# A change to a kernel

A Trainium2 kernel in Tile. Each change is traced through the code before it is run; then its result is given, and at the end why.

## The inputs

From the reference program:

~~~python
D_MODEL = 1024
BATCH = 1
SEQ = 512
DEPTH = 2
DA_HEADS = 4
DA_QK_DIM = 64
DA_V_DIM = 2 * DA_QK_DIM
DA_WIDTH = DA_HEADS * DA_V_DIM
Q_BLOCK = 128
HG_HEADS = 4
HG_K = 128
HG_V = 128
HG_KW = HG_HEADS * HG_K
HG_WIDTH = HG_HEADS * HG_V
HG_CHUNK = 64
SG_GROUPS = 8
SG_CHUNK = 128
SG_WIDTH = D_MODEL
SG_GROUP_DIM = SG_WIDTH // SG_GROUPS
REL_BUCKETS = 32
REL_MAX_DIST = 128
D_FF = -(-8 * D_MODEL // (3 * 256)) * 256
N_EVEN = (DEPTH + 1) // 2
N_ODD = DEPTH // 2
EVEN_SPLITS = (DA_WIDTH, DA_WIDTH, DA_WIDTH, HG_KW, HG_KW, HG_KW, HG_WIDTH, HG_WIDTH)
EVEN_IN = sum(EVEN_SPLITS)
ODD_IN = 2 * SG_WIDTH
EPS = 1e-6
kernel_name = 'hybrid_diffattn_hgrn2_sgu_encoder'
_drawn_inputs = setup_inputs
def setup_inputs(seed: int = 0) -> dict:
    key = jax.random.key(seed)
    ks = jax.random.split(key, 22)
    def nrm(k, shape, scale):
        return jax.random.normal(k, shape, jnp.float32) * scale
    return {
        'x': nrm(ks[0], (BATCH, SEQ, D_MODEL), 1.0),
        'rel_bias': nrm(ks[1], (REL_BUCKETS, DA_HEADS), 0.5),
        'norm_mix': 1.0 + nrm(ks[2], (DEPTH, D_MODEL), 0.02),
        'norm_ffn': 1.0 + nrm(ks[3], (DEPTH, D_MODEL), 0.02),
        'norm_final': 1.0 + nrm(ks[4], (D_MODEL,), 0.02),
        'w_in_even': nrm(ks[5], (N_EVEN, D_MODEL, EVEN_IN), D_MODEL ** -0.5),
        'w_out_even': nrm(ks[6], (N_EVEN, DA_WIDTH + HG_WIDTH, D_MODEL), (DA_WIDTH + HG_WIDTH) ** -0.5),
        'lambda_q1': nrm(ks[7], (N_EVEN, DA_QK_DIM), 0.1),
        'lambda_k1': nrm(ks[8], (N_EVEN, DA_QK_DIM), 0.1),
        'lambda_q2': nrm(ks[9], (N_EVEN, DA_QK_DIM), 0.1),
        'lambda_k2': nrm(ks[10], (N_EVEN, DA_QK_DIM), 0.1),
        'da_subln': 1.0 + nrm(ks[11], (N_EVEN, DA_V_DIM), 0.02),
        'hg_lb_fwd': nrm(ks[12], (N_EVEN, HG_KW), 0.1),
        'hg_lb_bwd': nrm(ks[13], (N_EVEN, HG_KW), 0.1),
        'hg_norm': 1.0 + nrm(ks[14], (N_EVEN, HG_V), 0.02),
        'w_in_odd': nrm(ks[15], (N_ODD, D_MODEL, ODD_IN), D_MODEL ** -0.5),
        'sg_norm': 1.0 + nrm(ks[16], (N_ODD, SG_WIDTH), 0.02),
        'sg_w': nrm(ks[17], (N_ODD, SG_GROUPS, SG_CHUNK, SG_CHUNK), SG_CHUNK ** -0.5),
        'sg_b': 1.0 + nrm(ks[18], (N_ODD, SG_GROUPS, SG_CHUNK), 0.1),
        'w_out_odd': nrm(ks[19], (N_ODD, SG_WIDTH, D_MODEL), SG_WIDTH ** -0.5),
        'w_ffn_in': nrm(ks[20], (DEPTH, D_MODEL, 2 * D_FF), D_MODEL ** -0.5),
        'w_ffn_out': nrm(ks[21], (DEPTH, D_FF, D_MODEL), D_FF ** -0.5),
    }
def setup_inputs(seed=0):
    import zlib
    import numpy as np
    out = dict(_drawn_inputs(seed))
    spreads = {}
    factors = {'norm_ffn': 3.325,
     'norm_final': 23.544,
     'lambda_q2': 6.661,
     'lambda_k2': 8.0,
     'da_subln': 4.415,
     'hg_norm': 6.483,
     'sg_norm': 106.75,
     'lambda_q1': 64.0,
     'lambda_k1': 64.0,
     'sg_b': 21.487}
    for name, (base, spread) in spreads.items():
        noise = np.random.default_rng([zlib.crc32(name.encode()), seed]).standard_normal(out[name].shape)
        drawn = base * np.exp(spread * noise) if base else spread * noise
        out[name] = __import__('jax').numpy.asarray(drawn.astype(out[name].dtype))
    for name, factor in factors.items():
        out[name] = (out[name] * factor).astype(out[name].dtype)
    return out
~~~

## The kernel

This version passes the check below. Lines that stand in the diff are not repeated here, as marked.

~~~python
# ... lines 1 to 3 stand in the diff
from concourse import mybir
from concourse.masks import make_identity
from concourse._compat import with_exitstack
F32 = mybir.dt.float32
F32R = mybir.dt.float32r
U8 = mybir.dt.uint8
AF = mybir.ActivationFunctionType
ALU = mybir.AluOpType
P = 128
S = 512
D = 1024
KC = D // P
NF = 2816 // P
# ... lines 17 to 23 stand in the diff
    tc: tile.TileContext,
    xT: bass.AP,
    we: bass.AP,
    wev: bass.AP,
    woe: bass.AP,
    wo: bass.AP,
    wov: bass.AP,
    woo: bass.AP,
    wfi: bass.AP,
    wfo: bass.AP,
    cols: bass.AP,
    lams: bass.AP,
    rel_bias: bass.AP,
    sgn: bass.AP,
    sgw: bass.AP,
    sgb: bass.AP,
    onehot: bass.AP,
    masks: bass.AP,
    out: bass.AP,
):
# ... lines 44 to 51 stand in the diff
    aux = ctx.enter_context(tc.tile_pool(name="aux", bufs=4, space=bass.MemoryType.PSUM))
# ... lines 53 to 58 stand in the diff
        return sp.tile(list(shape), dt, name=name)
    def pacc(name):
        return acc.tile([P, S], F32, tag="acc", name=name)
    def paux(name):
        return aux.tile([P, S], F32, tag="aux", name=name)
    def f32(ap):
# ... lines 65 to 72 stand in the diff
    plan += [wev[0, i] for i in range(4)]
# ... lines 74 to 92 stand in the diff
        src = plan[i]
        n = src.shape[-1]
        state["next"] += 1
        raw = wp.tile([P, D], F32, tag="raw", name=f"raw{i}")
        nc.sync.dma_start(raw[:, :n], src)
        hi = wp.tile([P, D], F32R, tag="whi", name=f"whi{i}")
        lo = wp.tile([P, D], F32R, tag="wlo", name=f"wlo{i}")
        A.copy(hi[:, :n], raw[:, :n])
        V.tensor_tensor(lo[:, :n], raw[:, :n], f32(hi)[:, :n], ALU.subtract)
        ready.append((hi, lo))
# ... lines 103 to 151 stand in the diff
                dg[:, i].rearrange("p (b c) -> p b c", b=NB),
                ident.rearrange("p (b c) -> p b c", b=1).broadcast_to([P, NB, P]),
# ... lines 154 to 167 stand in the diff
            xp = big(f"x_{self.name}{k}", F32R)
            A.activation(xp[:, 0], h, AF.Copy, scale=g)
            V.scalar_tensor_tensor(out=xp[:, 1], in0=h, scalar=g, in1=f32(xp)[:, 0],
                                   op0=ALU.mult, op1=ALU.subtract)
            self.xs.append(xp)
            self.square(h)
# ... lines 174 to 189 stand in the diff
    make_identity(nc, ident)
    ones = cst.tile([P, 1], F32, name="ones")
    G.memset(ones, 1.0)
    mhalf = cst.tile([P, NB], F32, name="mhalf")
# ... lines 194 to 208 stand in the diff
    G.tensor_copy(maskt, maskf)
    lb = cst.tile([P, 8], F32, name="lb")
    om = cst.tile([P, 8], F32, name="om")
    lraw = colt[:, 42:50]
    le = small("le", (P, 8))
    V.tensor_tensor(le, lraw, lraw, ALU.subtract)
    A.activation(le, le, AF.Exp)
    lr = small("lr", (P, 8))
    V.reciprocal(lr, le)
    V.tensor_tensor(le, le, lr, ALU.mult)
    V.tensor_tensor(lb, le, le, ALU.subtract)
    V.tensor_scalar(om, lb, -1.0, 1.0, ALU.mult, ALU.add)
    lt = tmp("lt", shape=(P, 256))
    nc.sync.dma_start(lt, lams.partition_broadcast(P))
    lprod = tmp("lprod", shape=(P, 128))
    lsum = small("lsum", (P, 2))
    for i in range(2):
        V.tensor_tensor_reduce(lprod[:, i * 64:i * 64 + 64], lt[:, i * 128:i * 128 + 64],
                               lt[:, i * 128 + 64:i * 128 + 128], 1.0, 0.0, ALU.mult, ALU.add,
                               lsum[:, i:i + 1])
    lexp = small("lexp", (P, 2))
    A.activation(lexp, lsum, AF.Exp)
    nlam = cst.tile([P, 1], F32, name="nlam")
    V.tensor_tensor(nlam, lexp[:, 1:2], lexp[:, 0:1], ALU.subtract)
    V.tensor_scalar(nlam, nlam, -0.2, 0.0, ALU.add, ALU.add)
# ... lines 234 to 407 stand in the diff
            mn = small("mn", (P, 2))
# ... lines 409 to 422 stand in the diff
            G.tensor_scalar(es[0], es[0], rs[:, 0:1], 0.0, ALU.mult, ALU.add)
            pr = tmp(f"pr{i}_{h}")
# ... lines 425 to 549 stand in the diff
        d = len(fin)
        n4.square(h)
        c = colt[:, 4 * KC + d:4 * KC + d + 1]
# ... lines 553 to 559 stand in the diff
        nc.sync.dma_start(out[d], fin[d])
def kernel(**inputs):
    import numpy as np
    import concourse.bacc as bacc
    from concourse.bass_utils import run_bass_kernel_spmd
    g = {k: np.asarray(v) for k, v in inputs.items()}
    def tiles(w):
        k, c = w.shape
        return np.ascontiguousarray(
            w.reshape(k // P, P, c // P, P).transpose(2, 1, 0, 3).reshape(c // P, P, k))
    def rows(w):
        return w.reshape(4, 2, P, S).transpose(0, 2, 1, 3).reshape(4, P, 2 * S)
    def col(v):
        return v.reshape(-1, P).T
    wie = g["w_in_even"][0]
    wio = g["w_in_odd"][0]
    cols = np.concatenate(
        [col(g["norm_mix"][0]), col(g["norm_ffn"][0]), col(g["norm_mix"][1]), col(g["norm_ffn"][1]),
         col(g["norm_final"]), col(g["da_subln"][0]), col(g["hg_norm"][0]), col(g["hg_lb_fwd"][0]),
         col(g["hg_lb_bwd"][0])], axis=1)
    lams = np.concatenate([g["lambda_q1"][0], g["lambda_k1"][0], g["lambda_q2"][0], g["lambda_k2"][0]])
    rel = np.arange(D) - (S - 1)
    n = np.abs(rel)
    edges = np.array([12, 16, 23, 32, 46, 64, 91])
# ... lines 584 to 590 stand in the diff
        "we": tiles(wie),
        "wev": np.stack([rows(wie[:, 1024:1536]), rows(wie[:, 3072:3584])]),
        "woe": tiles(g["w_out_even"][0]),
        "wo": tiles(wio[:, :D]),
        "wov": np.stack([rows(wio[:, D:D + S]), rows(wio[:, D + S:])]),
        "woo": tiles(g["w_out_odd"][0]),
        "wfi": np.stack([tiles(w) for w in g["w_ffn_in"]]),
        "wfo": np.stack([tiles(w) for w in g["w_ffn_out"]]),
        "cols": cols,
        "lams": lams,
        "rel_bias": g["rel_bias"],
        "sgn": g["sg_norm"][0],
        "sgw": g["sg_w"][0].transpose(2, 0, 1).reshape(P, D),
        "sgb": g["sg_b"][0].reshape(D),
        "onehot": onehot,
        "masks": masks,
    }
    arrays = {k: np.ascontiguousarray(v) for k, v in arrays.items()}
    nc = bacc.Bacc("TRN2", target_bir_lowering=False, num_devices=1)
    args = [nc.dram_tensor(k, v.shape, mybir.dt.from_np(v.dtype), kind="ExternalInput").ap()
            for k, v in arrays.items()]
    args.append(nc.dram_tensor("outT", (KC, P, S), F32, kind="ExternalOutput").ap())
    with tile.TileContext(nc) as tc:
        encoder_kernel(tc, *args)
    r = run_bass_kernel_spmd(nc, [arrays], core_ids=[0])
    o = r.results[0]["outT"]
    return np.ascontiguousarray(o.reshape(D, S).T).reshape(1, S, D)
~~~

## The check

Each version is built for the chip and then run in the instruction-level simulator with its race detector on. The run must end, and the outputs must be finite and agree with the reference within bounds. A version can fail by a data race, a semaphore race, a deadlock, NaN or inf, wrong values, a read of memory that it has not written, or a refusal by the build. The simulator fills memory that was never written with NaN and refuses most reads of bytes that still belong to an earlier tile. Tile gives a tile its slot at its first write; tiles of one tag take their slots in the order in which the code first writes them, while other ready work may be reordered; a deadlock over slots is found when the kernel is built.

## Change 1, to the kernel above

~~~diff
--- before.py
+++ after.py
@@ -1,3 +1,4 @@
+from collections import deque
 from contextlib import ExitStack
 import concourse.bass as bass
 import concourse.tile as tile
@@ -17,7 +18,48 @@
 NB = S // P
 EPS = 1e-6
 LOOKAHEAD = 3
-LEVELS = (1, 2, 4, 8, 16, 32, 64, 128, 256)
+N8 = 8
+LEVELS = (1, 2, 4, 8, 16, 32, 64)
+class Flow:
+    def __init__(self):
+        self.t = 0.0
+        self.fill = deque()
+        self.tasks = []
+        self.after = deque()
+    def spend(self, us):
+        self.t += us
+    def task(self, gen, wait=0.0):
+        self.tasks.append([self.t + wait, gen])
+    def when(self, cond, fn):
+        self.after.append((cond, fn))
+        self.settle()
+    def settle(self):
+        while self.after and self.after[0][0]():
+            self.after.popleft()[1]()
+    def advance(self, entry):
+        try:
+            w = next(entry[1])
+            entry[0] = self.t + w
+        except StopIteration:
+            self.tasks.remove(entry)
+        self.settle()
+    def run(self):
+        blocked = None
+        while self.fill or self.tasks:
+            due = [e for e in self.tasks if e[0] <= self.t]
+            if due:
+                self.advance(due[0])
+                continue
+            if self.fill and (blocked is None or blocked()):
+                try:
+                    blocked = next(self.fill[0])
+                except StopIteration:
+                    self.fill.popleft()
+                    blocked = None
+                continue
+            assert self.tasks
+            self.t = min(e[0] for e in self.tasks)
+        assert not self.after
 @with_exitstack
 def encoder_kernel(
     ctx: ExitStack,
@@ -44,8 +86,9 @@
     nc = tc.nc
     cst = ctx.enter_context(tc.tile_pool(name="cst", bufs=1))
     wp = ctx.enter_context(tc.tile_pool(name="wp", bufs=3))
-    bp = ctx.enter_context(tc.tile_pool(name="bp", bufs=34))
-    tp = ctx.enter_context(tc.tile_pool(name="tp", bufs=12))
+    bp = ctx.enter_context(tc.tile_pool(name="bp", bufs=18))
+    hp = ctx.enter_context(tc.tile_pool(name="hp", bufs=N8))
+    tp = ctx.enter_context(tc.tile_pool(name="tp", bufs=11))
     sp = ctx.enter_context(tc.tile_pool(name="sp", bufs=6))
     dp = ctx.enter_context(tc.tile_pool(name="dp", bufs=1, space=bass.MemoryType.DRAM))
     acc = ctx.enter_context(tc.tile_pool(name="acc", bufs=4, space=bass.MemoryType.PSUM))
@@ -53,6 +96,8 @@
     V, A, G, T = nc.vector, nc.scalar, nc.gpsimd, nc.tensor
     def big(name, dt=F32, shape=(P, 2, S)):
         return bp.tile(list(shape), dt, tag="big", name=name)
+    def huge(name, dt):
+        return hp.tile([P, 4, S], dt, tag="huge", name=name)
     def tmp(name, dt=F32, shape=(P, S)):
         return tp.tile(list(shape), dt, tag="tmp", name=name)
     def small(name, shape, dt=F32):
@@ -65,8 +110,17 @@
         return ap.bitcast(F32)
     def blk(ap, b):
         return ap[:, b * P:(b + 1) * P]
-    plan = []
-    plan += [we[m] for m in (12, 16, 20, 13, 17, 21)]
+    flow = Flow()
+    def mm(ps, lhsT, rhs, start, stop):
+        n = 1
+        for d in rhs.shape[1:]:
+            n *= d
+        if rhs.dtype == F32R:
+            flow.spend(0.216 * n / S)
+        else:
+            flow.spend(max(0.1, 0.218 * n / P))
+        T.matmul(ps, lhsT=lhsT, rhs=rhs, start=start, stop=stop)
+    plan = [we[m] for m in (12, 16, 20, 13, 17, 21)]
     plan += [wev[1, i] for i in range(4)]
     plan += [we[m] for m in (14, 18, 22, 15, 19, 23)]
     plan += [we[m] for m in (0, 4, 1, 5)]
@@ -74,19 +128,20 @@
     plan += [we[m] for m in (2, 6, 3, 7)]
     plan += [we[m] for m in (28, 29, 30, 31)]
     plan += [woe[m] for m in range(KC)]
+    pieces = ((0, 8), (8, 16), (16, NF))
     def ffn_plan(l):
         r = []
         for m in range(NF):
             r += [wfi[l, m], wfi[l, NF + m]]
         for d in range(KC):
-            r += [wfo[l, d, :, k0 * P:k1 * P] for k0, k1 in ((0, 8), (8, 16), (16, NF))]
+            r += [wfo[l, d, :, k0 * P:k1 * P] for k0, k1 in pieces]
         return r
     plan += ffn_plan(0)
     plan += [wov[h, i] for h in range(2) for i in range(4)]
     plan += [wo[m] for m in range(KC)]
     plan += [woo[m] for m in range(KC)]
     plan += ffn_plan(1)
-    ready = []
+    ready = deque()
     state = {"next": 0}
     def emit_weight():
         i = state["next"]
@@ -103,49 +158,59 @@
     def weight():
         while len(ready) <= LOOKAHEAD and state["next"] < len(plan):
             emit_weight()
-        return ready.pop(0)
-    def mm3(ps, wt, k, xp, start, stop):
+        return ready.popleft()
+    def steps(ps, wt, k, xp, start, stop):
         hi, lo = wt
-        T.matmul(ps, lhsT=blk(hi, k), rhs=xp[:, 0], start=start, stop=False)
-        T.matmul(ps, lhsT=blk(hi, k), rhs=xp[:, 1], start=False, stop=False)
-        T.matmul(ps, lhsT=blk(lo, k), rhs=xp[:, 0], start=False, stop=stop)
-    def project(xs, name):
+        mm(ps, blk(hi, k), xp[:, 0], start, False)
+        yield
+        mm(ps, blk(hi, k), xp[:, 1], False, False)
+        yield
+        mm(ps, blk(lo, k), xp[:, 0], False, stop)
+        yield
+    def always():
+        return True
+    def project(norm, name, done, cond=always):
         wt = weight()
         ps = pacc(name)
         for k in range(KC):
-            mm3(ps, wt, k, xs[k], k == 0, k == KC - 1)
-        return ps
-    def project_natural(xs, name):
+            while len(norm.xs) <= k:
+                yield lambda: len(norm.xs) > k
+            yield from steps(ps, wt, k, norm.xs[k], k == 0, k == KC - 1)
+        flow.when(cond, lambda: done(ps))
+    def project_natural(norm, name, done, cond=always):
         ps = [pacc(f"{name}{t}") for t in range(NB)]
         for i in range(4):
             hi, lo = weight()
             for j in range(2):
                 k = 2 * i + j
+                while len(norm.xs) <= k:
+                    yield lambda: len(norm.xs) > k
                 wh = hi[:, j * S:(j + 1) * S]
                 wl = lo[:, j * S:(j + 1) * S]
                 for t in range(NB):
-                    xh, xl = blk(xs[k][:, 0], t), blk(xs[k][:, 1], t)
-                    T.matmul(ps[t], lhsT=xh, rhs=wh, start=k == 0, stop=False)
-                    T.matmul(ps[t], lhsT=xh, rhs=wl, start=False, stop=False)
-                    T.matmul(ps[t], lhsT=xl, rhs=wh, start=False, stop=k == KC - 1)
-        return ps
+                    xh, xl = blk(norm.xs[k][:, 0], t), blk(norm.xs[k][:, 1], t)
+                    mm(ps[t], xh, wh, k == 0, False)
+                    yield
+                    mm(ps[t], xh, wl, False, False)
+                    yield
+                    mm(ps[t], xl, wh, False, k == KC - 1)
+                    yield
+        flow.when(cond, lambda: done(ps))
     def split(pair, src):
         A.copy(pair[:, 0], src)
         V.tensor_tensor(pair[:, 1], src, f32(pair)[:, 0], ALU.subtract)
-    def rstat(sq, n, name):
+    def rstat(sqs, n, name):
         ps = paux(f"st_{name}")
         for t in range(NB):
-            T.matmul(ps[:, t:t + 1], lhsT=blk(sq, t), rhs=ones, start=True, stop=True)
+            for i, sq in enumerate(sqs):
+                mm(ps[:, t:t + 1], blk(sq, t), ones, i == 0, i == len(sqs) - 1)
         ms = small("ms", (P, NB))
         V.tensor_scalar(ms, ps[:, 0:NB], 1.0 / n, EPS, ALU.mult, ALU.add)
         r = small("rr", (P, NB))
         G.tensor_tensor(r, ms, mhalf, ALU.pow)
-        return r
-    def spread(r, name):
         rp = small("rp", (P, 2, NB), F32R)
         V.tensor_copy(rp[:, 0], r)
         V.tensor_tensor(rp[:, 1], r, f32(rp)[:, 0], ALU.subtract)
-        ps = paux(f"sp_{name}")
         dg = big(f"dg_{name}", F32R)
         for i in range(2):
             V.tensor_tensor(
@@ -154,14 +219,22 @@
                 f32(rp)[:, i].rearrange("p (b c) -> p b c", c=1).broadcast_to([P, NB, P]),
                 ALU.mult,
             )
-            T.matmul(ps, lhsT=onesr, rhs=dg[:, i], start=i == 0, stop=i == 1)
+        return r, dg
+    def spread(dg, name):
+        ps = paux(f"sp_{name}")
+        for i in range(2):
+            mm(ps, onesr, dg[:, i], i == 0, i == 1)
         return ps
+    rp = ctx.enter_context(tc.tile_pool(name="rp", bufs=2))
     class Norm:
         def __init__(self, gain, name):
             self.gain = gain
             self.name = name
             self.xs = []
             self.sq = None
+            self.n = 0
+            self.R = None
+            self.col = None
         def add(self, h):
             k = len(self.xs)
             g = colt[:, self.gain * KC + k:self.gain * KC + k + 1]
@@ -174,16 +247,21 @@
         def square(self, h):
             sq = tmp(f"sq_{self.name}")
             A.square(sq, h)
+            self.n += 1
             if self.sq is None:
                 self.sq = sq
+            elif self.n < KC:
+                G.tensor_tensor(self.sq, self.sq, sq, ALU.add)
             else:
-                G.tensor_tensor(self.sq, self.sq, sq, ALU.add)
-        def finish(self):
-            self.col = rstat(self.sq, D, self.name)
-            ps = spread(self.col, self.name)
+                flow.task(self.finish(sq), 2.5)
+        def finish(self, sq):
+            self.col, dg = rstat([self.sq, sq], D, self.name)
+            yield 4.0
+            ps = spread(dg, self.name)
             self.R = rp.tile([P, S], F32, tag="R", name=f"R_{self.name}")
             A.copy(self.R, ps)
-    rp = ctx.enter_context(tc.tile_pool(name="rp", bufs=2))
+        def ok(self):
+            return self.R is not None
     colt = cst.tile([P, 50], F32, name="colt")
     nc.sync.dma_start(colt, cols)
     ident = cst.tile([P, P], F32, name="ident")
@@ -194,15 +272,14 @@
     G.memset(mhalf, -0.5)
     onesr = cst.tile([P, P], F32R, name="onesr")
     V.tensor_copy(onesr, ones.broadcast_to([P, P]))
-    norm = Norm(0, "m0")
-    xin = []
+    n0 = Norm(0, "m0")
     for j in range(KC // 2):
         xt = big(f"xin{j}")
         nc.sync.dma_start(xt, xT[j])
         if j == 0:
             emit_weight()
         for i in range(2):
-            norm.add(xt[:, i])
+            n0.add(xt[:, i])
     maskt = cst.tile([P, 7, P], U8, name="maskt")
     maskf = big("maskf", shape=(P, 7, P))
     nc.sync.dma_start(maskf, masks)
@@ -234,174 +311,177 @@
     subln = cst.tile([P, 1], F32, name="subln")
     V.tensor_scalar(subln, colt[:, 40:41], 0.8, 0.0, ALU.mult, ALU.add)
     hgn = colt[:, 41:42]
-    oht = big("oht", shape=(P, D))
-    nc.sync.dma_start(oht[0:32], onehot)
-    rbt = small("rbt", (32, 4))
-    nc.sync.dma_start(rbt, rel_bias)
-    ut = big("ut", shape=(P, D))
-    for i in range(2):
-        ps = paux(f"u{i}")
-        T.matmul(ps[0:4], lhsT=rbt, rhs=oht[0:32, i * S:(i + 1) * S], start=True, stop=True)
-        V.tensor_copy(ut[0:4, i * S:(i + 1) * S], ps[0:4])
-    ud = dp.tile([4, D], F32, name="ud")
-    nc.sync.dma_start(ud, ut[0:4])
     um = dp.tile([4, P, D], F32, name="um")
-    nc.sync.dma_start(um, bass.AP(ud.tensor, ud.offset, [[D, 4], [0, P], [1, D]]))
-    norm.finish()
-    xs, R = norm.xs, norm.R
-    def gla_scores(h):
-        raws = []
-        for n in ("q", "zf", "zb"):
-            ps = project(xs, f"{n}{h}")
-            t = tmp(f"{n}r{h}")
-            V.tensor_tensor(t, ps, R, ALU.mult)
-            raws.append(t)
+    def bias_table():
+        oht = big("oht", shape=(P, D))
+        nc.sync.dma_start(oht[0:32], onehot)
+        rbt = small("rbt", (32, 4))
+        nc.sync.dma_start(rbt, rel_bias)
+        ut = big("ut", shape=(P, D))
+        yield 5.0
+        for i in range(2):
+            ps = paux(f"u{i}")
+            mm(ps[0:4], rbt, oht[0:32, i * S:(i + 1) * S], True, True)
+            V.tensor_copy(ut[0:4, i * S:(i + 1) * S], ps[0:4])
+        ud = dp.tile([4, D], F32, name="ud")
+        nc.sync.dma_start(ud, ut[0:4])
+        nc.sync.dma_start(um, bass.AP(ud.tensor, ud.offset, [[D, 4], [0, P], [1, D]]))
+    flow.task(bias_table(), 20.0)
+    done = set()
+    def gla(h, raws):
+        while h >= 2 and ("gla", h - 2) not in done:
+            yield 1.0
         qr, zf, zb = raws
-        W1, W2, T1 = big(f"W1_{h}"), big(f"W2_{h}"), big(f"T1_{h}")
+        W, TT = huge(f"W_{h}", F32), huge(f"T_{h}", F32)
         for i, z in ((0, zf), (1, zb)):
             c = 4 * i + h
-            A.activation(T1[:, i], z, AF.Sigmoid)
-            kk = W2 if i == 0 else W1
-            A.activation(kk[:, 1], z, AF.Sigmoid, scale=-1.0)
-            G.tensor_scalar(T1[:, i], T1[:, i], om[:, c:c + 1], lb[:, c:c + 1], ALU.mult, ALU.add)
-            G.tensor_scalar(kk[:, 1], kk[:, 1], om[:, c:c + 1], 0.0, ALU.mult, ALU.add)
+            kk = W[:, 1] if i == 0 else W[:, 3]
+            A.activation(TT[:, i], z, AF.Sigmoid)
+            A.activation(kk, z, AF.Sigmoid, scale=-1.0)
+            G.tensor_scalar(TT[:, i], TT[:, i], om[:, c:c + 1], lb[:, c:c + 1], ALU.mult, ALU.add)
+            G.tensor_scalar(kk, kk, om[:, c:c + 1], 0.0, ALU.mult, ALU.add)
         q = tmp(f"qs{h}")
         A.activation(q, qr, AF.Sigmoid)
         V.tensor_tensor(q, q, qr, ALU.mult)
-        V.tensor_tensor(W1[:, 0], q, T1[:, 0], ALU.mult)
-        V.tensor_tensor(W2[:, 0], q, T1[:, 1], ALU.mult)
+        V.tensor_tensor(W[:, 2], q, TT[:, 0], ALU.mult)
+        V.tensor_tensor(W[:, 0], q, TT[:, 1], ALU.mult)
         kfb = tmp(f"kfb{h}")
-        G.tensor_tensor(kfb, W2[:, 1], W1[:, 1], ALU.add)
+        G.tensor_tensor(kfb, W[:, 1], W[:, 3], ALU.add)
+        yield 8.0
         ps = paux(f"id{h}")
         for b in range(NB):
-            T.matmul(blk(ps, b), lhsT=blk(kfb, b), rhs=blk(q, b), start=True, stop=True)
+            mm(blk(ps, b), blk(kfb, b), blk(q, b), True, True)
         att = tmp(f"att{h}")
         A.copy(att, ps)
-        TT = big(f"TT_{h}", shape=(P, D))
-        cur, base, n = T1, 0, S
-        off = 0
-        keep = {}
-        for li, s in enumerate(LEVELS):
-            KQ = big(f"KQ{s}_{h}")
-            def half(w, i, s=s):
-                return w.rearrange("p a (n two s) -> p a n two s", two=2, s=s)[:, :, :, i, :]
-            A.copy(half(KQ, 0), half(W2, 0))
-            A.copy(half(KQ, 1), half(W1, 1))
-            if s <= 64:
+        part = list(W.ap[0])
+        w0 = W.offset
+        t0, n = TT.offset, S
+        nxt = 2 * S
+        def mixed(i, b, s):
+            off = w0 + i * S + b * P
+            return bass.AP(W.tensor, off, [part, [2 * s, P // (2 * s)], [s + 2 * S, 2], [1, s]])
+        def half(i, e, s):
+            return W[:, i:i + 2].rearrange("p a (n two s) -> p a n two s", two=2, s=s)[:, :, :, e, :]
+        for li, s in enumerate(LEVELS + (128,)):
+            if s < P:
                 ps = paux(f"lv{s}_{h}")
                 for b in range(NB):
-                    T.matmul(blk(ps, b), lhsT=blk(KQ[:, 1], b), rhs=blk(KQ[:, 0], b),
-                             start=True, stop=True)
+                    mm(blk(ps, b), mixed(1, b, s), mixed(0, b, s), True, True)
                 V.copy_predicated(
                     att.rearrange("p (b c) -> p b c", b=NB),
                     maskt[:, li:li + 1].broadcast_to([P, NB, P]),
                     ps.rearrange("p (b c) -> p b c", b=NB),
                 )
             else:
-                keep[s] = KQ
-            if s == 256:
-                break
-            c0 = cur[:, 0] if cur is T1 else cur[:, base:base + n]
-            step = S if cur is T1 else n
-            part = list(c0.ap[0])
-            te = bass.AP(c0.tensor, c0.offset, [part, [step, 2], [2, n // 2], [0, s]])
-            to = bass.AP(c0.tensor, c0.offset + 1 + step, [part, [-step, 2], [2, n // 2], [0, s]])
-            V.tensor_tensor(half(W1, 1), half(W1, 1), te, ALU.mult)
-            V.tensor_tensor(half(W2, 0), half(W2, 0), to, ALU.mult)
-            if s < 128:
-                nt = TT[:, off:off + n].rearrange("p (a m) -> p a m", a=2)
-                t0 = bass.AP(c0.tensor, c0.offset, [part, [step, 2], [2, n // 2]])
-                t1 = bass.AP(c0.tensor, c0.offset + 1, [part, [step, 2], [2, n // 2]])
-                G.tensor_tensor(nt, t0, t1, ALU.mult)
-                cur, base, n, off = TT, off, n // 2, off + n
-        pairs = []
-        for b in range(NB):
-            ps = paux(f"off{b}_{h}")
-            p1 = b ^ 1
-            oh = 1 - b // 2
-            T.matmul(blk(ps, p1), lhsT=blk(keep[128][:, 1], b), rhs=blk(keep[128][:, 0], p1),
-                     start=True, stop=True)
-            T.matmul(ps[:, oh * 256:oh * 256 + 256], lhsT=blk(keep[256][:, 1], b),
-                     rhs=keep[256][:, 0, oh * 256:oh * 256 + 256], start=True, stop=True)
-            ap = big(f"ap{b}_{h}", F32R)
-            pieces = [(att, b * P, b * P + P)]
-            if b > 0:
-                pieces.append((ps, 0, b * P))
-            if b < NB - 1:
-                pieces.append((ps, b * P + P, S))
-            for src, c0, c1 in pieces:
-                A.copy(ap[:, 0, c0:c1], src[:, c0:c1])
-                V.tensor_tensor(ap[:, 1, c0:c1], src[:, c0:c1], f32(ap)[:, 0, c0:c1], ALU.subtract)
-            pairs.append(ap)
-        return pairs
-    def values(name):
-        ps = project_natural(xs, name)
-        vs = []
-        for t in range(NB):
-            vr = tmp(f"{name}r{t}")
-            A.activation(vr, ps[t], AF.Copy, scale=norm.col[:, t:t + 1])
-            vp = big(f"{name}p{t}", F32R)
-            split(vp, vr)
-            vs.append(vp)
-        return vs
-    def weigh(vs, pairs, h, name):
+                p1 = paux(f"pa_{h}")
+                for b in range(NB):
+                    mm(blk(p1, b), blk(W[:, 3 if b % 2 else 1], b),
+                       blk(W[:, 0 if b % 2 else 2], b ^ 1), True, True)
+                hi = huge(f"ah_{h}", F32R)
+                lo = huge(f"al_{h}", F32R)
+                def diag(x):
+                    return bass.AP(x.tensor, x.offset, [part, [5 * P, NB], [1, P]])
+                def near(x):
+                    return bass.AP(x.tensor, x.offset + P, [part, [10 * P, 2], [3 * P, 2], [1, P]])
+                def put(view, src):
+                    A.copy(view(hi), src)
+                    V.tensor_tensor(view(lo), src, view(f32(hi)), ALU.subtract)
+                put(near, p1.rearrange("p (a b c) -> p a b c", a=2, b=2))
+                put(diag, att.rearrange("p (b c) -> p b c", b=NB))
+            te = bass.AP(TT.tensor, t0, [part, [n, 2], [2, n // 2], [0, s]])
+            to = bass.AP(TT.tensor, t0 + 1 + n, [part, [-n, 2], [2, n // 2], [0, s]])
+            V.tensor_tensor(half(2, 1, s), half(2, 1, s), te, ALU.mult)
+            V.tensor_tensor(half(0, 0, s), half(0, 0, s), to, ALU.mult)
+            if s < P:
+                m = n // 2
+                nt = bass.AP(TT.tensor, TT.offset + nxt, [part, [m, 2], [1, m]])
+                a0 = bass.AP(TT.tensor, t0, [part, [n, 2], [2, m]])
+                a1 = bass.AP(TT.tensor, t0 + 1, [part, [n, 2], [2, m]])
+                G.tensor_tensor(nt, a0, a1, ALU.mult)
+                t0, n, nxt = TT.offset + nxt, m, nxt + 2 * m
+            yield 3.0
+        for e in range(2):
+            p2 = paux(f"pf{e}_{h}")
+            for j in range(2):
+                b = 2 * e + j
+                oh = (1 - e) * 256
+                mm(p2[:, j * 256:j * 256 + 256], blk(W[:, 3 if e else 1], b),
+                   W[:, 0 if e else 2, oh:oh + 256], True, True)
+            def far(x, e=e, oh=oh):
+                return x[:, 2 * e:2 * e + 2, oh:oh + 256]
+            put(far, p2.rearrange("p (a c) -> p a c", a=2))
+        yield 4.0
+        while "vi" not in done:
+            yield 1.0
+        yield from weigh(vals["vi"], hi, lo, h, "b", gla_out)
+        done.add(("gla", h))
+    vals = {}
+    def values(name, norm):
+        def fin(ps):
+            hi, lo = huge(f"{name}h", F32R), huge(f"{name}l", F32R)
+            for t in range(NB):
+                c = norm.col[:, t:t + 1]
+                A.activation(hi[:, t], ps[t], AF.Copy, scale=c)
+                V.scalar_tensor_tensor(out=lo[:, t], in0=ps[t], scalar=c, in1=f32(hi)[:, t],
+                                       op0=ALU.mult, op1=ALU.subtract)
+            vals[name] = (hi, lo)
+            done.add(name)
+        return fin
+    def weigh(vs, hi, lo, h, name, fin):
+        vh, vl = vs
         ps = paux(f"o_{name}{h}")
         for b in range(NB):
-            vh, vl = blk(vs[b][:, 0], h), blk(vs[b][:, 1], h)
-            T.matmul(ps, lhsT=vh, rhs=pairs[b][:, 0], start=b == 0, stop=False)
-            T.matmul(ps, lhsT=vh, rhs=pairs[b][:, 1], start=False, stop=False)
-            T.matmul(ps, lhsT=vl, rhs=pairs[b][:, 0], start=False, stop=b == NB - 1)
+            mm(ps, blk(vh[:, b], h), hi[:, b], b == 0, False)
+            mm(ps, blk(vh[:, b], h), lo[:, b], False, False)
+            mm(ps, blk(vl[:, b], h), hi[:, b], False, b == NB - 1)
         o = tmp(f"or_{name}{h}")
-        A.copy(o, ps)
         sq = tmp(f"os_{name}{h}")
         A.square(sq, ps)
-        r = rstat(sq, P, f"{name}{h}")
-        return o, spread(r, f"{name}{h}")
-    onorm = []
-    opair = []
-    def gla_out(vs, pairs, h):
-        o, ps = weigh(vs, pairs, h, "b")
+        A.copy(o, ps)
+        yield 2.0
+        _, dg = rstat([sq], P, f"{name}{h}")
+        yield 4.0
+        ps = spread(dg, f"{name}{h}")
+        fin(h, o, ps)
+    ons = {}
+    def gla_out(h, o, ps):
         if h % 2 == 0:
-            opair.append(big(f"on{h}"))
-        on = opair[-1][:, h % 2]
+            ons[h] = big(f"on{h}")
+        on = ons[h - h % 2][:, h % 2]
         V.scalar_tensor_tensor(out=on, in0=o, scalar=hgn, in1=ps, op0=ALU.mult, op1=ALU.mult)
-        onorm.append(on)
-    pend = gla_scores(0)
-    p1 = gla_scores(1)
-    vi = values("vi")
-    gla_out(vi, pend, 0)
-    pend = p1
-    p2 = gla_scores(2)
-    gla_out(vi, pend, 1)
-    p3 = gla_scores(3)
-    gla_out(vi, p2, 2)
-    gla_out(vi, p3, 3)
-    def da_probs(h):
+    mix = {}
+    oas = {}
+    def da_out(h, o, ps):
+        V.scalar_tensor_tensor(out=o, in0=o, scalar=subln, in1=ps, op0=ALU.mult, op1=ALU.mult)
+        if h % 2 == 0:
+            oas[h] = huge(f"oa{h}", F32R)
+        pr = oas[h - h % 2][:, 2 * (h % 2):2 * (h % 2) + 2]
+        split(pr, o)
+        mix[h] = pr
+    def da(h, q, k):
+        while h >= 2 and ("da", h - 2) not in done:
+            yield 1.0
         bt = big(f"bt{h}", shape=(P, 896))
         rows = um[h]
         nc.sync.dma_start(bt, bass.AP(rows.tensor, rows.offset + P - 1, [[D - 1, P], [1, 896]]))
-        ps = project(xs, f"dq{h}")
-        q = tmp(f"dq_{h}")
-        V.scalar_tensor_tensor(out=q, in0=ps, scalar=0.125, in1=R, op0=ALU.mult, op1=ALU.mult)
-        Q = big(f"Q_{h}", F32R)
+        QK = huge(f"QK_{h}", F32R)
+        Q, Kh = QK[:, 0:2], QK[:, 2:4]
+        Qf, Kf = f32(QK)[:, 0:2], f32(QK)[:, 2:4]
+        Kl = big(f"Kl_{h}", F32R)
         lo, hi = slice(0, 64), slice(64, 128)
         A.copy(Q[lo, 0], q[lo])
         A.copy(Q[hi, 1], q[hi])
-        V.tensor_tensor(Q[hi, 0], q[lo], f32(Q)[lo, 0], ALU.subtract)
-        V.tensor_tensor(Q[lo, 1], q[hi], f32(Q)[hi, 1], ALU.subtract)
-        ps = project(xs, f"dk{h}")
-        k = tmp(f"dk_{h}")
-        V.tensor_tensor(k, ps, R, ALU.mult)
-        Kh = big(f"Kh_{h}", F32R)
-        Kl = big(f"Kl_{h}", F32R)
+        V.tensor_tensor(Q[hi, 0], q[lo], Qf[lo, 0], ALU.subtract)
+        V.tensor_tensor(Q[lo, 1], q[hi], Qf[hi, 1], ALU.subtract)
         G.memset(f32(Kl)[hi, 0], 0.0)
         G.memset(f32(Kl)[lo, 1], 0.0)
         A.copy(Kh[lo, 0], k[lo])
         A.copy(Kh[hi, 0], k[lo])
         A.copy(Kh[hi, 1], k[hi])
         A.copy(Kh[lo, 1], k[hi])
-        V.tensor_tensor(Kl[lo, 0], k[lo], f32(Kh)[lo, 0], ALU.subtract)
-        V.tensor_tensor(Kl[hi, 1], k[hi], f32(Kh)[hi, 1], ALU.subtract)
+        V.tensor_tensor(Kl[lo, 0], k[lo], Kf[lo, 0], ALU.subtract)
+        V.tensor_tensor(Kl[hi, 1], k[hi], Kf[hi, 1], ALU.subtract)
+        yield 6.0
         probs = []
         for i in range(NB):
             es = []
@@ -409,14 +489,15 @@
             sm = small("sm", (P, 2))
             for m in range(2):
                 ps = paux(f"s{m}_{i}_{h}")
-                T.matmul(ps, lhsT=blk(Q[:, m], i), rhs=Kh[:, m], start=True, stop=False)
-                T.matmul(ps, lhsT=blk(Q[:, m], i), rhs=Kl[:, m], start=False, stop=True)
+                mm(ps, blk(Q[:, m], i), Kh[:, m], True, False)
+                mm(ps, blk(Q[:, m], i), Kl[:, m], False, True)
                 e = tmp(f"e{m}_{i}_{h}")
                 b0 = 384 - i * P
                 V.tensor_tensor_reduce(e, ps, bt[:, b0:b0 + S], -1.0, 0.0, ALU.add, ALU.min,
                                        mn[:, m:m + 1])
                 A.activation(e, e, AF.Exp, bias=mn[:, m:m + 1], scale=-1.0, accum_out=sm[:, m:m + 1])
                 es.append(e)
+                yield 1.0
             rs = small("rs", (P, 2))
             V.reciprocal(rs, sm)
             V.tensor_tensor(rs[:, 1:2], rs[:, 1:2], nlam, ALU.mult)
@@ -425,125 +506,203 @@
             V.scalar_tensor_tensor(out=pr, in0=es[1], scalar=rs[:, 1:2], in1=es[0],
                                    op0=ALU.mult, op1=ALU.add)
             probs.append(pr)
-        pairs = []
+        yield 4.0
+        ph, pl = huge(f"ph_{h}", F32R), huge(f"pl_{h}", F32R)
         for c in range(NB):
             ps = paux(f"pt{c}_{h}")
             for i in range(NB):
+                flow.spend(0.213)
                 T.transpose(out=blk(ps, i), in_=blk(probs[i], c), identity=ident)
-            pt = big(f"pt{c}_{h}", F32R)
-            split(pt, ps)
-            pairs.append(pt)
-        return pairs
-    oa = []
-    def da_out(vs, pairs, h):
-        o, ps = weigh(vs, pairs, h, "a")
-        V.scalar_tensor_tensor(out=o, in0=o, scalar=subln, in1=ps, op0=ALU.mult, op1=ALU.mult)
-        pr = big(f"oa{h}", F32R)
-        split(pr, o)
-        oa.append(pr)
-    p0 = da_probs(0)
-    p1 = da_probs(1)
-    vd = values("vd")
-    da_out(vd, p0, 0)
-    da_out(vd, p1, 1)
-    p2 = da_probs(2)
-    da_out(vd, p2, 2)
-    p3 = da_probs(3)
-    da_out(vd, p3, 3)
-    ob = []
+            A.copy(ph[:, c], ps)
+            V.tensor_tensor(pl[:, c], ps, f32(ph)[:, c], ALU.subtract)
+            yield 0.5
+        yield 2.0
+        while "vd" not in done:
+            yield 1.0
+        yield from weigh(vals["vd"], ph, pl, h, "a", da_out)
+        done.add(("da", h))
+    raw = {}
+    def take(h, n, factor=1.0):
+        def fin(ps):
+            t = tmp(f"{n}r{h}")
+            if factor == 1.0:
+                V.tensor_tensor(t, ps, n0.R, ALU.mult)
+            else:
+                V.scalar_tensor_tensor(out=t, in0=ps, scalar=factor, in1=n0.R,
+                                       op0=ALU.mult, op1=ALU.mult)
+            raw[n, h] = t
+            if n == "zb":
+                flow.task(gla(h, [raw[x, h] for x in ("q", "zf", "zb")]))
+            if n == "dk":
+                flow.task(da(h, raw["dq", h], raw["dk", h]))
+        return fin
+    def gate(h):
+        def fin(ps):
+            g = tmp(f"gr{h}")
+            V.tensor_tensor(g, ps, n0.R, ALU.mult)
+            A.activation(g, g, AF.Silu)
+            G.tensor_tensor(g, g, ons[h - h % 2][:, h % 2], ALU.mult)
+            pr = big(f"ob{h}", F32R)
+            split(pr, g)
+            mix[NB + h] = pr
+        return fin
+    def gla_in(h):
+        for n in ("q", "zf", "zb"):
+            flow.fill.append(project(n0, f"{n}{h}", take(h, n), n0.ok))
+    def da_in(h):
+        flow.fill.append(project(n0, f"dq{h}", take(h, "dq", 0.125), n0.ok))
+        flow.fill.append(project(n0, f"dk{h}", take(h, "dk"), n0.ok))
+    gla_in(0)
+    gla_in(1)
+    flow.fill.append(project_natural(n0, "vi", values("vi", n0), n0.ok))
+    gla_in(2)
+    gla_in(3)
+    da_in(0)
+    da_in(1)
+    flow.fill.append(project_natural(n0, "vd", values("vd", n0), n0.ok))
+    da_in(2)
+    da_in(3)
     for h in range(NB):
-        ps = project(xs, f"g{h}")
-        g = tmp(f"gr{h}")
-        V.tensor_tensor(g, ps, R, ALU.mult)
-        A.activation(g, g, AF.Silu)
-        G.tensor_tensor(g, g, onorm[h], ALU.mult)
-        pr = big(f"ob{h}", F32R)
-        split(pr, g)
-        ob.append(pr)
-    hs = [big(f"h{j}") for j in range(KC // 2)]
-    for j in range(KC // 2):
-        nc.sync.dma_start(hs[j], xT[j])
-    def residual_out(mx, name, nrm, pieces=None):
+        flow.fill.append(project(n0, f"g{h}", gate(h), lambda h=h: ("gla", h) in done))
+    hs = []
+    def load_residual():
+        for j in range(KC // 2):
+            hs.append(big(f"h{j}"))
+            nc.sync.dma_start(hs[j], xT[j])
+        return
+        yield
+    flow.fill.append(load_residual())
+    def residual(d, ps, nrm):
+        hd = hs[d // 2][:, d % 2]
+        V.tensor_tensor(hd, hd, ps, ALU.add)
+        nrm(hd)
+    def out_group(mx, ds, name, nrm):
+        tiles = []
+        for d in ds:
+            tiles.append([d, pacc(f"{name}{d}"), weight(), list(range(KC))])
+        while tiles:
+            for t in tiles:
+                av = [k for k in t[3] if k in mx]
+                if av:
+                    break
+            else:
+                yield lambda: any(k in mx for t in tiles for k in t[3])
+                continue
+            k = av[0]
+            yield from steps(t[1], t[2], k, mx[k], len(t[3]) == KC, len(t[3]) == 1)
+            t[3].remove(k)
+            if not t[3]:
+                tiles.remove(t)
+                residual(t[0], t[1], nrm)
+    def out_proj(mx, name, nrm, first):
+        flow.fill.append(out_group(mx, range(first), name, nrm))
+        for d in range(first, KC):
+            flow.fill.append(out_group(mx, [d], name, nrm))
+    def down(d, gs, name, nrm):
+        ps = pacc(f"{name}{d}")
+        for k0, k1 in pieces:
+            wt = weight()
+            for k in range(k0, k1):
+                while k not in gs:
+                    yield lambda: k in gs
+                yield from steps(ps, (wt[0][:, 0:], wt[1]), k - k0, gs[k], k == 0, k == NF - 1)
+        residual(d, ps, nrm)
+    def ffn(norm, nrm, name):
+        gs, ts, store = {}, {}, {}
+        def gated(m):
+            def fin(ps):
+                t = tmp(f"t{m}{name}")
+                V.tensor_tensor(t, ps, norm.R, ALU.mult)
+                A.activation(t, t, AF.Silu)
+                G.tensor_tensor(t, t, norm.R, ALU.mult)
+                ts[m] = t
+            return fin
+        def upped(m):
+            def fin(ps):
+                t = ts.pop(m)
+                V.tensor_tensor(t, t, ps, ALU.mult)
+                if m < 2 * N8:
+                    if m % 2 == 0:
+                        store[m] = huge(f"g{m}{name}", F32R)
+                    gp = store[m - m % 2][:, 2 * (m % 2):2 * (m % 2) + 2]
+                else:
+                    gp = big(f"g{m}{name}", F32R)
+                split(gp, t)
+                gs[m] = gp
+            return fin
+        for m in range(NF):
+            flow.fill.append(project(norm, f"fg{m}{name}", gated(m), norm.ok))
+            flow.fill.append(project(norm, f"fu{m}{name}", upped(m), norm.ok))
         for d in range(KC):
-            ps = pacc(f"{name}{d}")
-            if pieces is None:
-                wt = weight()
-                for k in range(KC):
-                    mm3(ps, wt, k, mx[k], k == 0, k == KC - 1)
-            else:
-                for k0, k1 in pieces:
-                    wt = weight()
-                    for k in range(k0, k1):
-                        mm3(ps, wt, k - k0, mx[k], k == 0, k == NF - 1)
-            hd = hs[d // 2][:, d % 2]
-            V.tensor_tensor(hd, hd, ps, ALU.add)
-            nrm(hd)
-    def ffn(norm, nrm, name):
-        xs, R = norm.xs, norm.R
-        gs = []
-        for m in range(NF):
-            ps = project(xs, f"fg{m}{name}")
-            t = tmp(f"t{m}{name}")
-            V.tensor_tensor(t, ps, R, ALU.mult)
-            A.activation(t, t, AF.Silu)
-            G.tensor_tensor(t, t, R, ALU.mult)
-            ps = project(xs, f"fu{m}{name}")
-            V.tensor_tensor(t, t, ps, ALU.mult)
-            gp = big(f"g{m}{name}", F32R)
-            split(gp, t)
-            gs.append(gp)
-        residual_out(gs, f"fo{name}", nrm, pieces=((0, 8), (8, 16), (16, NF)))
+            flow.fill.append(down(d, gs, f"fo{name}", nrm))
     n1 = Norm(1, "f0")
-    residual_out(oa + ob, "oe", n1.add)
-    n1.finish()
+    out_proj(mix, "oe", n1.add, 3)
     n2 = Norm(2, "m1")
     ffn(n1, n2.add, "a")
-    n2.finish()
-    xs, R = n2.xs, n2.R
-    sgnt = big("sgnt", shape=(P, D))
-    nc.sync.dma_start(sgnt, sgn.partition_broadcast(P))
-    sgbt = big("sgbt", shape=(P, D))
-    nc.sync.dma_start(sgbt, sgb.partition_broadcast(P))
-    sgwt = big("sgwt", shape=(P, D))
-    nc.sync.dma_start(sgwt, sgw)
-    vg = [big(f"vg{t}", shape=(P, D)) for t in range(NB)]
-    ss = small("ss", (P, 2, NB))
+    odd = {}
+    def odd_load():
+        for n, src in (("sgn", sgn.partition_broadcast(P)), ("sgb", sgb.partition_broadcast(P)), ("sgw", sgw)):
+            odd[n] = big(f"{n}t", shape=(P, D))
+            nc.sync.dma_start(odd[n], src)
+        odd["vg"] = [big(f"vg{t}", shape=(P, D)) for t in range(NB)]
+        odd["ss"] = small("ss", (P, 2, NB))
+        return
+        yield
+    mx = {}
+    def odd_v(hf):
+        def fin(ps):
+            vg, ss = odd["vg"], odd["ss"]
+            for t in range(NB):
+                vv = vg[t][:, hf * S:(hf + 1) * S]
+                A.activation(vv, ps[t], AF.Gelu, scale=n2.col[:, t:t + 1])
+                scr = tmp(f"scr{hf}{t}")
+                V.tensor_tensor_reduce(scr, vv, vv, 1.0, 0.0, ALU.mult, ALU.add, ss[:, hf, t:t + 1])
+            if hf == 1:
+                sm = small("ssum", (P, NB))
+                V.tensor_tensor(sm, ss[:, 0], ss[:, 1], ALU.add)
+                V.tensor_scalar(sm, sm, 1.0 / D, EPS, ALU.mult, ALU.add)
+                r2 = small("r2", (P, NB))
+                G.tensor_tensor(r2, sm, mhalf, ALU.pow)
+                for half in range(2):
+                    for t in range(NB):
+                        vv = vg[t][:, half * S:(half + 1) * S]
+                        V.scalar_tensor_tensor(out=vv, in0=vv, scalar=r2[:, t:t + 1],
+                                               in1=odd["sgn"][:, half * S:(half + 1) * S],
+                                               op0=ALU.mult, op1=ALU.mult)
+                flow.task(mixer(), 12.0)
+        return fin
+    us = {}
+    def odd_u(g):
+        def fin(ps):
+            u = tmp(f"uo{g}")
+            V.tensor_tensor(u, ps, n2.R, ALU.mult)
+            A.activation(u, u, AF.Gelu)
+            us[g] = u
+        return fin
+    def mixer():
+        for g in range(KC):
+            pm = paux(f"mix{g}")
+            for t in range(NB):
+                mm(blk(pm, t), blk(odd["vg"][t], g), blk(odd["sgw"], g), True, True)
+            y = tmp(f"y{g}")
+            V.tensor_tensor(y.rearrange("p (b c) -> p b c", b=NB),
+                            pm.rearrange("p (b c) -> p b c", b=NB),
+                            blk(odd["sgb"], g).rearrange("p (b c) -> p b c", b=1).broadcast_to([P, NB, P]),
+                            ALU.add)
+            while g not in us:
+                yield 0.5
+            V.tensor_tensor(y, y, us.pop(g), ALU.mult)
+            pr = big(f"mx{g}", F32R)
+            split(pr, y)
+            mx[g] = pr
+            yield 1.0
+    flow.fill.append(odd_load())
     for hf in range(2):
-        ps = project_natural(xs, f"vo{hf}")
-        for t in range(NB):
-            vv = vg[t][:, hf * S:(hf + 1) * S]
-            A.activation(vv, ps[t], AF.Gelu, scale=n2.col[:, t:t + 1])
-            scr = tmp(f"scr{hf}{t}")
-            V.tensor_tensor_reduce(scr, vv, vv, 1.0, 0.0, ALU.mult, ALU.add, ss[:, hf, t:t + 1])
-    sm = small("ssum", (P, NB))
-    V.tensor_tensor(sm, ss[:, 0], ss[:, 1], ALU.add)
-    V.tensor_scalar(sm, sm, 1.0 / D, EPS, ALU.mult, ALU.add)
-    r2 = small("r2", (P, NB))
-    G.tensor_tensor(r2, sm, mhalf, ALU.pow)
-    for t in range(NB):
-        for hf in range(2):
-            vv = vg[t][:, hf * S:(hf + 1) * S]
-            V.scalar_tensor_tensor(out=vv, in0=vv, scalar=r2[:, t:t + 1],
-                                   in1=sgnt[:, hf * S:(hf + 1) * S], op0=ALU.mult, op1=ALU.mult)
-    mx = []
+        flow.fill.append(project_natural(n2, f"vo{hf}", odd_v(hf), n2.ok))
     for g in range(KC):
-        ps = project(xs, f"uo{g}")
-        u = tmp(f"uo{g}")
-        V.tensor_tensor(u, ps, R, ALU.mult)
-        A.activation(u, u, AF.Gelu)
-        pm = paux(f"mix{g}")
-        for t in range(NB):
-            T.matmul(blk(pm, t), lhsT=blk(vg[t], g), rhs=blk(sgwt, g), start=True, stop=True)
-        y = tmp(f"y{g}")
-        V.tensor_tensor(y.rearrange("p (b c) -> p b c", b=NB), pm.rearrange("p (b c) -> p b c", b=NB),
-                        blk(sgbt, g).rearrange("p (b c) -> p b c", b=1).broadcast_to([P, NB, P]), ALU.add)
-        G.tensor_tensor(y, y, u, ALU.mult)
-        pr = big(f"mx{g}", F32R)
-        split(pr, y)
-        mx.append(pr)
+        flow.fill.append(project(n2, f"uo{g}", odd_u(g), n2.ok))
     n3 = Norm(3, "f1")
-    residual_out(mx, "oo", n3.add)
-    n3.finish()
+    out_proj(mx, "oo", n3.add, 2)
     n4 = Norm(4, "fin")
     fin = []
     def last(h):
@@ -553,7 +712,7 @@
         A.activation(h, h, AF.Copy, scale=c)
         fin.append(h)
     ffn(n3, last, "b")
-    n4.finish()
+    flow.run()
     for d in range(KC):
         eng = G if d in (1, 4, 7) else V
         eng.tensor_tensor(fin[d], fin[d], n4.R, ALU.mult)
@@ -584,7 +743,7 @@
     bucket = np.where(rel > 0, 16, 0) + np.where(n < 8, n, 8 + (n[:, None] >= edges[None]).sum(1))
     onehot = (np.arange(32)[:, None] == bucket[None, :]).astype(np.float32)
     t = np.arange(P)
-    masks = np.stack([((t[:, None] // s) ^ (t[None, :] // s)) == 1 for s in LEVELS[:7]], axis=1)
+    masks = np.stack([((t[:, None] // s) ^ (t[None, :] // s)) == 1 for s in LEVELS], axis=1)
     masks = masks.astype(np.float32)
     arrays = {
         "xT": g["x"][0].T.reshape(4, 2, P, S).transpose(0, 2, 1, 3),
~~~

### Trace

1. The diff, in order.
- Imports and `LEVELS`: 9 levels become 7; `N8 = 8`.
- `Flow`: a build-time ordering of the emitted code, with fill generators, timed tasks and `after` callbacks.
- Pools: `bp` 34 to 18 slots, new `hp` of 8 slots of [P,4,S], `tp` 12 to 11.
- `mm`, a plain function, and `steps`, `project`, `project_natural`, generators that write `acc` tiles; the two projections take weights in order.
- `rstat`, `spread`, `Norm`: two squares are summed in PSUM; `finish` becomes a task.
- `bias_table`: the same work as a task.
- `gla`: `W` and `TT` are huge tiles, operands are hand-built APs, and `hi`/`lo` hold the pair matrix.
- `values`, `weigh`, `da`, gates: huge tiles `vi`, `vd`, `QK`, `ph`, `pl`, `oa`.
- `out_group`, `down`, `ffn`: 16 gated pairs in 8 huge tiles, 6 in `big`.
- Odd layer: `odd_load`, `odd_v`, `odd_u`, `mixer`.
- `flow.run()` before the final scaling; the mask uses `LEVELS`.

2. Space. Before: 34*4 + 12*2 = 160 KiB in `bp` and `tp`. After: 18*4 + 8*8 + 11*2 = 72 + 64 + 22 = 158 KiB. `wp`, `rp`, `cst` and `sp` keep their shapes and buffer counts. The total falls by 2 KiB, so space closes.

3. `mixed(i, b, s)`. Does it give the old `KQ`? For i=0 the even blocks come from `W[:,0]` and the odd blocks from offset `s + 2*S`, which is `W[:,2]` at position s. The old `KQ[:,0]` took even from `W2[:,0]` and odd from `W1[:,0]`, now `W[:,0]` and `W[:,2]`. For i=1 the pair is `W[:,1]` and `W[:,3]`, the old `W2[:,1]` and `W1[:,1]`. All steps after the first stay within the 2048-element row, as the Trainium skill's SBUF page demands for later dims. At s=64 it is one group [128,1],[1088,2],[1,64], 128 columns. This closes.

4. `TT` halving. Level s=1 uses t0=0, n=512, and `nt` goes to 1024 with m=256. Then nxt = 1024+512 = 1536, next m=128, nxt 1792, and so on. At s=64 (n=8) m=4, and the sum stays below 2048. At s=128, n=4 and each half has two pairs, which covers 2*2*128 columns. The s=128 products are applied after `p1`, and the far blocks then read the scaled `W`. For e=0, `W[:,1]` is the left key and `W[:,2]` the right query; the old `KQ256` had first-half Q from `W2[:,0]`, second-half Q from `W1[:,0]`, first-half K from `W2[:,1]`. These agree.

5. Pair matrix coverage. `diag` steps 5P: blocks (0,0),(1,1),(2,2),(3,3). `near` starts at P with steps 10P and 3P: flat blocks 1, 4, 11, 14, which are (0,1),(1,0),(2,3),(3,2). `far` writes rows 0-1, columns 256-511, and the mirror. All 16 blocks are written before `weigh` reads them.

6. Norm. `self.n < KC` accumulates squares 1 to 7 and the eighth goes to `finish`. In `rstat` each column's two matmuls run start then stop, consecutively, so no other column's start falls between. `n4` uses `square` directly, so n reaches 8 there as well. `finish` writes `R` before callbacks gated by `ok` read it. This closes.

7. Huge slots in the mixers. Does gla(2) stall? A rough timeline gives vi h/l, W_2, T_2, W_3, T_3, QK_0, ah_2 live, and al_2 would be the ninth. T_2's last reads are the `te`/`to` products at s=128, which need only the `pa_2` matmuls and not `al_2`. That work can run ahead, T_2 is released, and `al_2` takes its slot. Later, W_2 leaves after the far matmuls, and ah_3 and al_3 fit once gla(2) is weighed. No cycle is found here.

8. `big` slots in the first FFN. hs is 4, `n1.xs` 8, and `g16`..`g21` are 6: exactly 18. During `down`, `n1.xs` is free, and `n2.xs` grows to 8 beside 4 + 6, again 18. `dg_m1` comes after the last down has released the six gated tiles. This closes, with nothing to spare.

9. `big` slots in the odd layer. `odd_load` writes `sgnt`, `sgbt`, `sgwt`: 3. hs still holds 4, because `residual` for "oo" reads and writes `hd` later. `n2.xs` holds 8, because `project(n2, f"uo{g}", ...)` reads all of them, up to g=7. That is 15. `odd_v(0)` then first-writes `vg[0]`, `vg[1]`, `vg[2]` by `A.activation(vv, ps[t], AF.Gelu, ...)`: 16, 17, 18. `vg[3]` is the nineteenth. (`dg_m1` is released by `spread`, and the first FFN's tiles are gone.) Which of the 18 can be released without `vg[3]`?

10. Each holder in turn.
- `sgnt` is last read by the scaling with `r2`, which needs `ss` of all four t, hence `vg[3]`.
- `sgbt`, `sgwt` and `vg[0..2]` are last read in `mixer`, whose first group already multiplies `blk(odd["vg"][t], g)` for t=3.
- hs waits for `mx`, which the mixer writes.
- `n2.xs` waits only for the matmuls of `vo1` and of `uo0`..`uo7`, which do not use `vg[3]`. These are the only way out, so reordering must be tested.

11. Can `uo0`..`uo7` run ahead? `acc` has 4 slots. `vo0_3` is held, since its reader is the blocked activation into `vg[3]`. vo1_0..2 can take the three others, but vo1_3 then has no slot; its matmuls keep vo1's first three weights in the 3 `wp` slots, so the fourth, for k=6 and 7, gets none and vo1_0..2 cannot end. No `acc` slot remains for the `uo` projections. Even with a slot, to release it `odd_u` runs `u = tmp(f"uo{g}")` and `V.tensor_tensor(u, ps, n2.R, ALU.mult)`. That `u` is a tile of tag `tmp`.

12. Order in tag `tmp`. `odd_v(0)` writes `scr00`, `scr01`, `scr02`, `scr03` in that order, where `V.tensor_tensor_reduce(scr, vv, vv, ...)` for t=3 reads `vg[3]`. The fill queue has vo0, vo1, then uo0, and the `vo0` callback is emitted as vo0 ends (n2 finishes about 6.5 modelled µs after its last square, well inside vo0's 96*0.216 = 20.7), so `scr03` is earlier in code than every `uo` tile. First writes of one tag keep code order, so `uo0` cannot be written before `scr03`, and `scr03` waits for `vg[3]`. The hf=1 `scr` tiles also queue behind `scr03`, though the activations into `vg[0..2]` do not need them.

13. The cycle: `vg[3]` waits for a `big` slot; the only candidates are `n2.xs`; they need vo1 and uo0..uo7; these need `acc` slots; vo0_3 holds one until `vg[3]` is written, and vo1_0..2 hold the other three until vo1's fourth weight comes, which waits for the matmuls of vo1_3, which has no `acc` slot. Could the `uo` projections be drained, given `acc` slots? Their `tmp` tiles wait behind `scr03`, and `scr03` waits for `vg[3]`, so no. The earlier version had 34 slots, which covered 19 with room.

14. Remaining places. The last FFN again needs 4 + 8 + 6 = 18, as in step 8. `out_group` takes `weight()` in plan order: three tiles for "oe", two for "oo", in line with 3 `wp` slots and 4 `acc` slots. `pieces` agrees with the weight plan. Operand types are legal: GpSimd touches no PSUM, and the mixer's multiplication is on VectorE in SBUF.

15. Forecast. Arithmetic and coverage close in steps 3 to 6. The certain fault is the odd layer's nineteenth live `big` tile against 18 slots, with the one escape through `uo` barred by the `tmp` order. It does not depend on timing, so the build should report a deadlock over slots. A shape check on the hand-built matmul operands remains a lesser possibility of an earlier refusal.

Verdict before the run: it deadlocks (chance of passing: 9 in 100).

### Result

The version was refused by the build.

~~~text
AssertionError: matmul: the stationary operand (lhsT) lowers to [[2048, 128], [2, 64], [1025, 2]], which must be a [K, M] pattern with exactly one free dimension (got 3 dims including the partition dim); slice or rearrange lhsT so its free dims merge (the compiler back end: "RHS AP can only have one free dimension")
  line 51, in run: self.advance(due[0])
  line 41, in advance: w = next(entry[1])
  line 369, in gla: mm(blk(ps, b), mixed(1, b, s), mixed(0, b, s), True, True)
  line 122, in mm: T.matmul(ps, lhsT=lhsT, rhs=rhs, start=start, stop=stop)
~~~

## Trying a fix

The message names the call in `gla` at line 369. The stationary operand `mixed(1, b, s)` lowers to [[2048, 128], [2, 64], [1025, 2]], where one free dimension is allowed. At s = 1, `mixed` builds [2, 64], [s + 2*S, 2] = [1025, 2] and [1, 1]; the last drops out. No level merges the row step. The change set this off by dropping the gathered `KQ`. A repair must supply keys with one free dimension; copies into one `big` tile do, and gathered queries spare a three-dimensional moving operand. Two printed faults behind it are mended too. Heads 0 and 1 both poll for "vd", so `da_out(1)` may run first and find no `oas[0]`; `gla_out` is alike. Steps 9 to 13 count nineteen `big` tiles; `vg` moves to two idle huge tiles.

~~~diff
--- before.py
+++ after.py
@@ -358,14 +358,17 @@
         t0, n = TT.offset, S
         nxt = 2 * S
-        def mixed(i, b, s):
-            off = w0 + i * S + b * P
-            return bass.AP(W.tensor, off, [part, [2 * s, P // (2 * s)], [s + 2 * S, 2], [1, s]])
+        def mixed(i, s):
+            off = w0 + i * S
+            return bass.AP(W.tensor, off, [part, [2 * s, S // (2 * s)], [s + 2 * S, 2], [1, s]])
         def half(i, e, s):
             return W[:, i:i + 2].rearrange("p a (n two s) -> p a n two s", two=2, s=s)[:, :, :, e, :]
         for li, s in enumerate(LEVELS + (128,)):
             if s < P:
+                KQ = big(f"KQ{s}_{h}")
+                for i in range(2):
+                    A.copy(KQ[:, i].rearrange("p (n two s) -> p n two s", two=2, s=s), mixed(i, s))
                 ps = paux(f"lv{s}_{h}")
                 for b in range(NB):
-                    mm(blk(ps, b), mixed(1, b, s), mixed(0, b, s), True, True)
+                    mm(blk(ps, b), blk(KQ[:, 1], b), blk(KQ[:, 0], b), True, True)
                 V.copy_predicated(
                     att.rearrange("p (b c) -> p b c", b=NB),
@@ -446,6 +449,6 @@
     ons = {}
     def gla_out(h, o, ps):
-        if h % 2 == 0:
-            ons[h] = big(f"on{h}")
+        if h - h % 2 not in ons:
+            ons[h - h % 2] = big(f"on{h}")
         on = ons[h - h % 2][:, h % 2]
         V.scalar_tensor_tensor(out=on, in0=o, scalar=hgn, in1=ps, op0=ALU.mult, op1=ALU.mult)
@@ -454,6 +457,6 @@
     def da_out(h, o, ps):
         V.scalar_tensor_tensor(out=o, in0=o, scalar=subln, in1=ps, op0=ALU.mult, op1=ALU.mult)
-        if h % 2 == 0:
-            oas[h] = huge(f"oa{h}", F32R)
+        if h - h % 2 not in oas:
+            oas[h - h % 2] = huge(f"oa{h}", F32R)
         pr = oas[h - h % 2][:, 2 * (h % 2):2 * (h % 2) + 2]
         split(pr, o)
@@ -645,5 +648,7 @@
             odd[n] = big(f"{n}t", shape=(P, D))
             nc.sync.dma_start(odd[n], src)
-        odd["vg"] = [big(f"vg{t}", shape=(P, D)) for t in range(NB)]
+        vgs = [huge(f"vg{i}", F32) for i in range(2)]
+        odd["vg"] = [vgs[t // 2][:, 2 * (t % 2):2 * (t % 2) + 2].rearrange("p a c -> p (a c)")
+                     for t in range(NB)]
         odd["ss"] = small("ss", (P, 2, NB))
         return
~~~

Every level hands the matmul plain 128-column blocks, either head of a pair may come first, and the odd layer holds 15 `big` tiles beside two huge ones. Pool space is unchanged. Later `mx` tiles exceed 18 live in code order, but the `uo` matmuls can run ahead and release slots. The remaining risk is another slot cycle in the mixers, where huge and `tmp` tiles are tight. Chance of passing: 58 in 100.

The patched version passed the check.

The patched version passed; it was not run on a chip. The patch cures the refused operand for the check. It gives up the in-place gather, adding two ScalarE copies and a short-lived `big` tile per level below 128. Keys alone could go into a `tmp` tile. No run tested the `ons`, `oas` or `vg` hunks alone, so those two faults are not proven.

## Why change 1 failed

The rule comes from the message: a matmul's stationary operand may have one free dimension. Two merge only when the outer step equals the inner count times the inner step, and here the inner step jumps from `W[:,1]` to `W[:,3]`. Before the change `blk(KQ[:, 1], b)`, a contiguous 128-column slice of a copied tile, protected these lines.

On a chip. The build refuses this version, so no program exists and nothing reaches a chip.

The trace in hindsight. Step 3 is the one that went wrong. It tested `mixed` for its values and for staying inside the row, and closed without asking whether a stationary operand may have several free dimensions. The line `mm(..., mixed(1, b, s), ...)` against the old `lhsT=blk(KQ[:, 1], b)` showed the new kind of operand. Step 14's "Operand types are legal" repeated the omission, and step 15 forecast a slot deadlock, which the build did not report, and left the shape as "a lesser possibility".

The run stopped before the odd layer of steps 9 to 13. The patched version has no nineteenth `big` tile at that place, since `vg` is in two huge tiles. That the failing version would deadlock there is likely, not run. The trace also did not ask which head of a pair reaches `da_out` or `gla_out` first; no printed run shows that order.

To carry over. When a change replaces a copied matmul operand by a hand-built access pattern, write out the pattern of `lhsT` for every loop trip and check that its free dims merge into one in each.
